# A change to a kernel

A Trainium2 kernel in Tile. Each change is traced through the code before it is run; then its result is given, and at the end why.

## The reference

~~~python
import jax, jax.numpy as jnp
from jax import lax
import numpy as np
D_MODEL = 1024
BATCH = 1
SEQ = 512
DEPTH = 2
N_A_LAYERS = DEPTH // 2
N_B_LAYERS = DEPTH - N_A_LAYERS
HG_EXPAND = 128
HG_HEADS = D_MODEL // HG_EXPAND
HG_DV = D_MODEL // HG_HEADS
HG_CHUNK = 32
ATT_HEAD_DIM = 64
ATT_Q_HEADS = D_MODEL // ATT_HEAD_DIM
ATT_KV_HEADS = 2
ATT_GROUP = ATT_Q_HEADS // ATT_KV_HEADS
WINDOW = 128
D_FF = 2816
CONV_WIDTH = 3
EPS = 1e-6
kernel_name = 'yoco_hgrn2_swa_sink_alibi_convffn'
F32 = jnp.float32
def rms_norm(x, g):
    xf = x.astype(F32)
    xf = xf * lax.rsqrt(jnp.mean(xf * xf, axis=-1, keepdims=True) + EPS)
    return (xf * g.astype(F32)).astype(x.dtype)
def alibi_slopes(n_heads):
    return jnp.asarray(2.0 ** (-8.0 * np.arange(1, n_heads + 1) / n_heads), F32)
def hgrn2_chunked(q, k, v, logf):
    b_, s_, h_, dk = q.shape
    dv = v.shape[-1]
    n_chunks = s_ // HG_CHUNK
    def to_chunks(t):
        return t.reshape(b_, n_chunks, HG_CHUNK, h_, t.shape[-1]).transpose(1, 0, 3, 2, 4)
    qc, kc, vc, gc = to_chunks(q), to_chunks(k), to_chunks(v), to_chunks(logf)
    causal = jnp.tril(jnp.ones((HG_CHUNK, HG_CHUNK), bool))[:, :, None]
    def step(state, inp):
        qb, kb, vb, gb = inp
        cum = jnp.cumsum(gb, axis=2)
        o_inter = jnp.einsum('bhtk,bhkv->bhtv', qb * jnp.exp(cum), state)
        rel = cum[:, :, :, None, :] - cum[:, :, None, :, :]
        decay = jnp.exp(jnp.where(causal, rel, -jnp.inf))
        scores = jnp.einsum('bhtk,bhsk,bhtsk->bhts', qb, kb, decay)
        o_intra = jnp.einsum('bhts,bhsv->bhtv', scores, vb)
        last = cum[:, :, -1:, :]
        new_state = (jnp.exp(last[:, :, 0, :])[..., None] * state
                     + jnp.einsum('bhsk,bhsv->bhkv', kb * jnp.exp(last - cum), vb))
        return new_state, o_inter + o_intra
    s0 = jnp.zeros((b_, h_, dk, dv), F32)
    _, o = lax.scan(step, s0, (qc, kc, vc, gc))
    return o.transpose(1, 0, 3, 2, 4).reshape(b_, s_, h_, dv)
def hgrn2_mixer(x, w_in, lower_bound, out_norm, w_out):
    b_, s_, _ = x.shape
    q, f, i, g = jnp.split(x @ w_in, 4, axis=-1)
    q = jax.nn.silu(q.astype(F32)) * HG_EXPAND ** -0.5
    forget = lower_bound + (1.0 - lower_bound) * jax.nn.sigmoid(f.astype(F32))
    logf = jnp.log(forget)
    k = 1.0 - forget
    heads = lambda t: t.reshape(b_, s_, HG_HEADS, -1)
    o = hgrn2_chunked(heads(q), heads(k), heads(i.astype(F32)), heads(logf))
    o = rms_norm(o, out_norm) * jax.nn.silu(heads(g.astype(F32)))
    return o.reshape(b_, s_, D_MODEL).astype(x.dtype) @ w_out
def shared_kv(h, kv_norm, w_kv):
    b_, s_, _ = h.shape
    k, v = jnp.split(rms_norm(h, kv_norm) @ w_kv, 2, axis=-1)
    return (k.reshape(b_, s_, ATT_KV_HEADS, ATT_HEAD_DIM),
            v.reshape(b_, s_, ATT_KV_HEADS, ATT_HEAD_DIM))
def swa_sink_attention(x, k, v, w_q, sinks, w_o):
    b_, s_, _ = x.shape
    nb = s_ // WINDOW
    q = (x @ w_q).reshape(b_, nb, WINDOW, ATT_KV_HEADS, ATT_GROUP, ATT_HEAD_DIM)
    def band(t):
        tb = t.reshape(b_, nb, WINDOW, ATT_KV_HEADS, ATT_HEAD_DIM)
        prev = jnp.pad(tb[:, :-1], ((0, 0), (1, 0), (0, 0), (0, 0), (0, 0)))
        return jnp.concatenate([prev, tb], axis=2)
    kb, vb = band(k), band(v)
    scores = jnp.einsum('bnqkgd,bnskd->bnkgqs', q.astype(F32), kb.astype(F32)) * ATT_HEAD_DIM ** -0.5
    q_idx = jnp.arange(WINDOW)[:, None] + WINDOW
    k_idx = jnp.arange(2 * WINDOW)[None, :]
    dist = q_idx - k_idx
    key_abs = (jnp.arange(nb) * WINDOW)[:, None] + jnp.arange(2 * WINDOW)[None, :] - WINDOW
    valid = ((dist >= 0) & (dist < WINDOW))[None] & (key_abs >= 0)[:, None, :]
    slopes = alibi_slopes(ATT_Q_HEADS).reshape(ATT_KV_HEADS, ATT_GROUP)
    scores = scores - slopes[:, :, None, None] * dist.astype(F32)
    scores = jnp.where(valid[None, :, None, None], scores, -jnp.inf)
    sink = sinks.astype(F32).reshape(ATT_KV_HEADS, ATT_GROUP)[None, None, :, :, None, None]
    m = jnp.maximum(jnp.max(scores, axis=-1, keepdims=True), sink)
    e = jnp.exp(scores - m)
    probs = e / (jnp.sum(e, axis=-1, keepdims=True) + jnp.exp(sink - m))
    out = jnp.einsum('bnkgqs,bnskd->bnqkgd', probs, vb.astype(F32))
    return out.reshape(b_, s_, ATT_Q_HEADS * ATT_HEAD_DIM).astype(x.dtype) @ w_o
def conv_ffn(x, w_up, conv_w, conv_b, w_down):
    s_ = x.shape[1]
    gate, val = jnp.split(x @ w_up, 2, axis=-1)
    gp = jnp.pad(gate, ((0, 0), (CONV_WIDTH - 1, 0), (0, 0)))
    conv = conv_b
    for j in range(CONV_WIDTH):
        conv = conv + conv_w[j] * gp[:, j:j + s_]
    return (jax.nn.silu(conv) * val) @ w_down
def setup_inputs(seed: int = 0) -> dict:
    key = jax.random.key(seed)
    ks = jax.random.split(key, 18)
    D = D_MODEL
    HQD = ATT_Q_HEADS * ATT_HEAD_DIM
    KVD = ATT_KV_HEADS * ATT_HEAD_DIM
    def w(k, shape, fan_in):
        return jax.random.normal(k, shape, F32) * fan_in ** -0.5
    def gain(k, shape):
        return 1.0 + 0.02 * jax.random.normal(k, shape, F32)
    return {
        'x': jax.random.normal(ks[0], (BATCH, SEQ, D), F32),
        'hg_norm': gain(ks[1], (N_A_LAYERS, D)),
        'hg_w_in': w(ks[2], (N_A_LAYERS, D, 4 * D), D),
        'hg_lb_logits': 0.1 * jax.random.normal(ks[3], (N_A_LAYERS + 1, D), F32),
        'hg_out_norm': gain(ks[4], (N_A_LAYERS, HG_DV)),
        'hg_w_out': w(ks[5], (N_A_LAYERS, D, D), D),
        'kv_norm': gain(ks[6], (D,)),
        'w_kv': w(ks[7], (D, 2 * KVD), D),
        'attn_norm': gain(ks[8], (N_B_LAYERS, D)),
        'attn_w_q': w(ks[9], (N_B_LAYERS, D, HQD), D),
        'attn_sinks': 0.5 * jax.random.normal(ks[10], (N_B_LAYERS, ATT_Q_HEADS), F32),
        'attn_w_o': w(ks[11], (N_B_LAYERS, HQD, D), HQD),
        'ffn_norm': gain(ks[12], (DEPTH, D)),
        'ffn_w_up': w(ks[13], (DEPTH, D, 2 * D_FF), D),
        'ffn_conv_w': w(ks[14], (DEPTH, CONV_WIDTH, D_FF), CONV_WIDTH),
        'ffn_conv_b': 0.02 * jax.random.normal(ks[15], (DEPTH, D_FF), F32),
        'ffn_w_down': w(ks[16], (DEPTH, D_FF, D), D_FF),
        'final_norm': gain(ks[17], (D,)),
    }
def reference(x, hg_norm, hg_w_in, hg_lb_logits, hg_out_norm, hg_w_out, kv_norm, w_kv,
              attn_norm, attn_w_q, attn_sinks, attn_w_o, ffn_norm, ffn_w_up, ffn_conv_w,
              ffn_conv_b, ffn_w_down, final_norm):
    lower_bounds = jnp.cumsum(jax.nn.softmax(hg_lb_logits.astype(F32), axis=0), axis=0)
    h = x
    k_sh, v_sh = None, None
    for layer in range(DEPTH):
        if layer < N_A_LAYERS:
            a = layer
            h = h + hgrn2_mixer(rms_norm(h, hg_norm[a]), hg_w_in[a], lower_bounds[a],
                                hg_out_norm[a], hg_w_out[a])
        else:
            bi = layer - N_A_LAYERS
            if bi == 0:
                k_sh, v_sh = shared_kv(h, kv_norm, w_kv)
            h = h + swa_sink_attention(rms_norm(h, attn_norm[bi]), k_sh, v_sh,
                                       attn_w_q[bi], attn_sinks[bi], attn_w_o[bi])
        h = h + conv_ffn(rms_norm(h, ffn_norm[layer]), ffn_w_up[layer], ffn_conv_w[layer],
                         ffn_conv_b[layer], ffn_w_down[layer])
    return rms_norm(h, final_norm)
_drawn_inputs = setup_inputs
def setup_inputs(seed=0):
    import zlib
    import numpy as np
    out = dict(_drawn_inputs(seed))
    spreads = {}
    factors = {'hg_norm': 2.838,
     'hg_lb_logits': 6.956,
     'hg_out_norm': 4.387,
     'kv_norm': 8.0,
     'attn_norm': 8.0,
     'attn_sinks': 89.925,
     'ffn_norm': 3.058,
     'ffn_conv_b': 4.302,
     'final_norm': 23.687}
    for name, (base, spread) in spreads.items():
        noise = np.random.default_rng([zlib.crc32(name.encode()), seed]).standard_normal(out[name].shape)
        drawn = base * np.exp(spread * noise) if base else spread * noise
        out[name] = __import__('jax').numpy.asarray(drawn.astype(out[name].dtype))
    for name, factor in factors.items():
        out[name] = (out[name] * factor).astype(out[name].dtype)
    return out
~~~

## The kernel

This version passes the check below.

~~~python
from contextlib import ExitStack
import numpy as np
import concourse.bass as bass
import concourse.tile as tile
from concourse import mybir
from concourse._compat import with_exitstack
F32 = mybir.dt.float32
F32R = mybir.dt.float32r
U8 = mybir.dt.uint8
AF = mybir.ActivationFunctionType
ALU = mybir.AluOpType
P = 128
D = 1024
S = 512
KT = D // P
NT = S // P
HEADS = 8
FF = 2816
FT = FF // P
EPS = 1e-6
QH = 16
HD = 64
BIG = 3.0e38
SLOPES = [float(np.float32(2.0 ** (-8.0 * (i + 1) / QH))) for i in range(QH)]
MASKS = ((1, 2, 0, 1), (2, 4, 0, 2), (4, 8, 2, 4), (4, 8, 0, 2), (8, 16, 0, 8), (16, 32, 8, 16),
         (16, 32, 0, 8))
V_HG, V_KV, V_AT, V_F0, V_F1, V_FIN, V_LB0, V_LB1 = (8 * i for i in range(8))
V_ON = 64
V_CW = 65
V_CB = V_CW + 2 * 3 * FT
V_SK = V_CB + 2 * FT
NV = V_SK + QH
WARM = 10
C_ID = 0
C_ONE = C_ID + P
C_DIST = C_ONE + P
NCON = C_DIST + 2 * P
@with_exitstack
def trunk(ctx: ExitStack, tc: tile.TileContext, xT, vec, w_qf, w_ig, w_ho, w_kv, w_q, w_o,
          w_up, w_dn, con, msk, out):
    nc = tc.nc
    V, A, G, PE = nc.vector, nc.scalar, nc.gpsimd, nc.tensor
    cpool = ctx.enter_context(tc.tile_pool(name="cpool", bufs=1))
    act = ctx.enter_context(tc.tile_pool(name="act", bufs=40))
    tmp = ctx.enter_context(tc.tile_pool(name="tmp", bufs=2))
    wraw = ctx.enter_context(tc.tile_pool(name="wraw", bufs=4))
    wsp = ctx.enter_context(tc.tile_pool(name="wsp", bufs=3))
    small = ctx.enter_context(tc.tile_pool(name="small", bufs=4))
    psm = ctx.enter_context(tc.tile_pool(name="psm", bufs=2, space=bass.MemoryType.PSUM))
    psa = ctx.enter_context(tc.tile_pool(name="psa", bufs=2, space=bass.MemoryType.PSUM))
    count = [0]
    def nm(s):
        count[0] += 1
        return f"{s}_{count[0]}"
    def slot(dt=F32):
        return act.tile([P, S], dt, tag="a", name=nm("a"))
    def work(tag, shape=(P, S), bufs=2, dt=F32):
        return tmp.tile(list(shape), dt, tag=tag, name=nm(tag), bufs=bufs)
    def mm_bank():
        return psm.tile([P, S], F32, tag="mm", name=nm("mm"))
    def bk_bank():
        return psm.tile([P, S], F32, tag="bk", name=nm("bk"))
    turn = [0]
    def any_bank():
        turn[0] += 1
        return mm_bank() if turn[0] % 2 else bk_bank()
    def aux_pair():
        return psa.tile([P, NT, 256], F32, tag="ax", name=nm("ax"))
    def aux_bank():
        return aux_pair()[:, 0:2].rearrange("p a b -> p (a b)")
    def weights(src, n, parts=1, before=lambda i: None):
        raw = wraw.tile([P, 1024], F32, tag="raw", name=nm("raw"))
        hi = wsp.tile([P, 1024], F32R, tag="whi", name=nm("whi"))
        lo = wsp.tile([P, 1024], F32R, tag="wlo", name=nm("wlo"))
        for i in range(parts):
            c = slice(i * n // parts, (i + 1) * n // parts)
            before(i)
            nc.sync.dma_start(raw[:, c], src[:, c])
            A.copy(hi[:, c], raw[:, c])
            V.tensor_tensor(lo[:, c], raw[:, c], hi[:, c].bitcast(F32), op=ALU.subtract)
        return hi, lo
    def three(ps, ah, al, bh, bl, first, last):
        PE.matmul(ps, ah, bh, start=first, stop=False)
        PE.matmul(ps, ah, bl, start=False, stop=False)
        PE.matmul(ps, al, bh, start=False, stop=last)
    h = cpool.tile([P, KT, S], F32, name="h")
    vecs = cpool.tile([P, NV], F32, name="vecs")
    cons = cpool.tile([P, NCON], F32, name="cons")
    masks = cpool.tile([P, len(MASKS), NT, 64], U8, name="masks")
    nc.sync.dma_start(vecs, vec)
    ident = cons[:, C_ID:C_ID + P]
    ones = cons[:, C_ONE:C_ONE + P]
    distm = cons[:, C_DIST:C_DIST + 2 * P]
    nhalf = cpool.tile([P, 4], F32, name="nhalf")
    G.memset(nhalf, -0.5)
    wz = work("qr", dt=F32R)
    G.memset(wz.bitcast(F32), 0.0)
    wp = mm_bank()
    for i in range(WARM):
        PE.matmul(wp, wz[:, 0:P], wz, start=True, stop=True)
    def col(c):
        return vecs[:, c:c + 1]
    class Norm:
        def __init__(self, gains):
            self.gains = gains
            self.xs = [[] for _ in gains]
            self.acc = None
        def feed(self, k, square=True):
            for i, g in enumerate(self.gains):
                hg = col(g + k)
                xh, xl = slot(F32R), slot(F32R)
                A.activation(xh, h[:, k], AF.Identity, scale=hg)
                V.scalar_tensor_tensor(xl, h[:, k], hg, xh.bitcast(F32), op0=ALU.mult,
                                       op1=ALU.subtract)
                self.xs[i].append((xh, xl))
            if square:
                self.square(k)
        def square(self, k):
            sq = work("acc", bufs=1) if k == 0 else work("kst")
            A.activation(sq, h[:, k], AF.Square)
            if k == 0:
                self.acc = sq
            else:
                G.tensor_tensor(self.acc, self.acc, sq, op=ALU.add)
        def early_square(self, k):
            if k < 4:
                sq = work("acc", bufs=1) if k == 0 else work("kst")
                G.tensor_tensor(sq, h[:, k], h[:, k], op=ALU.mult)
                if k == 0:
                    self.acc = sq
                else:
                    G.tensor_tensor(self.acc, self.acc, sq, op=ALU.add)
                return
            sq = work("state")
            A.activation(sq, h[:, k], AF.Square)
            if k == 4:
                self.late = sq
            else:
                V.tensor_tensor(self.late, self.late, sq, op=ALU.add)
            if k == KT - 1:
                V.tensor_tensor(self.acc, self.acc, self.late, op=ALU.add)
        def stats(self):
            ms = aux_bank()
            for t in range(NT):
                ts = slice(t * P, (t + 1) * P)
                PE.matmul(ms[:, t:t + 1], self.acc[:, ts], ones[:, 0:1], start=True, stop=True)
            var = small.tile([P, NT], F32, tag="var", name=nm("var"))
            V.tensor_scalar(var, ms[:, 0:NT], 1.0 / D, EPS, op0=ALU.mult, op1=ALU.add)
            self.tok = small.tile([P, NT], F32, tag="rtok", name=nm("rtok"), bufs=2)
            G.tensor_tensor(self.tok, var, nhalf, op=ALU.pow)
            dg = work("kst")
            for t in range(NT):
                V.tensor_scalar(dg[:, t * P:(t + 1) * P], ident, self.tok[:, t:t + 1], None,
                                op0=ALU.mult)
            ps = aux_bank()
            PE.matmul(ps, ones, dg, start=True, stop=True)
            self.bc = work("rbc")
            A.copy(self.bc, ps)
    def residual(ps, m, norm):
        V.tensor_tensor(h[:, m], h[:, m], ps, op=ALU.add)
        if norm is not None:
            norm.feed(m)
    def project(ps, src, xs, n=KT, first=True, last=True):
        hi, lo = weights(src, n * P)
        for k in range(n):
            ks = slice(k * P, (k + 1) * P)
            three(ps, hi[:, ks], lo[:, ks], *xs[k], first and k == 0, last and k == n - 1)
    norm = Norm([V_HG])
    lbe = small.tile([P, 2, HEADS], F32, tag="lbe", name="lbe", bufs=1)
    lbm = small.tile([P, HEADS], F32, tag="lbm", name="lbm", bufs=1)
    lb = small.tile([P, HEADS], F32, tag="lb", name="lb", bufs=1)
    omlb = small.tile([P, HEADS], F32, tag="omlb", name="omlb", bufs=1)
    def setup():
        mraw = work("qp", (P, S), 4)[:, 0:len(MASKS) * 64].rearrange("p (l t) -> p l t", t=64)
        nc.sync.dma_start(mraw, msk)
        for c in range(NT):
            V.tensor_copy(masks[:, :, c], mraw)
        l0, l1 = vecs[:, V_LB0:V_LB0 + 8], vecs[:, V_LB1:V_LB1 + 8]
        V.tensor_tensor(lbm, l0, l1, op=ALU.max)
        V.tensor_tensor(lbe[:, 0], l0, lbm, op=ALU.subtract)
        V.tensor_tensor(lbe[:, 1], l1, lbm, op=ALU.subtract)
        A.activation(lbe, lbe, AF.Exp)
        V.tensor_tensor(lbm, lbe[:, 0], lbe[:, 1], op=ALU.add)
        V.reciprocal(lbm, lbm)
        V.tensor_tensor(lb, lbe[:, 0], lbm, op=ALU.mult)
        V.tensor_scalar(omlb, lb, -1.0, 1.0, op0=ALU.mult, op1=ALU.add)
    def token_major(grp, gate, first=False):
        banks = [mm_bank().rearrange("p (t c) -> p t c", t=2) for _ in range(2)]
        for q in range(2):
            def arrive(i):
                if first:
                    k = 4 * q + i
                    nc.sync.dma_start(h[:, k], xT[:, k])
                    norm.feed(k, False)
                    if k < 4:
                        norm.early_square(k)
            hi, lo = weights(w_ig[grp * 2 + q], 1024, 4 if first else 1, arrive)
            if first and q == 1:
                nc.sync.dma_start(cons, con)
                for k in range(4, KT):
                    norm.early_square(k)
            for kk in range(4):
                k = 4 * q + kk
                xh, xl = norm.xs[0][k]
                ws = slice(kk * 256, (kk + 1) * 256)
                for t in range(NT):
                    ts = slice(t * P, (t + 1) * P)
                    ps = banks[t // 2][:, t % 2]
                    for i, (x, w) in enumerate(((xh, hi), (xh, lo), (xl, hi))):
                        PE.matmul(ps, x[:, ts], w[:, ws], start=k == 0 and t % 2 == 0 and i == 0,
                                  stop=k == KT - 1 and t % 2 == 1 and i == 2,
                                  skip_group_check=True)
        res = [slot().rearrange("p (t c) -> p t c", t=2) for _ in range(2)]
        if first:
            return lambda: token_out(res, banks, gate)
        return token_out(res, banks, gate)
    def token_out(res, banks, gate):
        for t in range(NT):
            r, ps = res[t // 2][:, t % 2], banks[t // 2][:, t % 2]
            rt = norm.tok[:, t:t + 1]
            if gate:
                sg = work("sgt", (P, 256))
                A.activation(sg, ps, AF.Sigmoid, scale=rt)
                V.scalar_tensor_tensor(r, ps, rt, sg, op0=ALU.mult, op1=ALU.mult)
            else:
                A.activation(r, ps, AF.Identity, scale=rt)
        return res
    def head_project(hd):
        if hd == 0:
            pair = aux_pair().rearrange("p (i a) b -> p i (a b)", i=2)
            psq, psf = pair[:, 0], pair[:, 1]
        else:
            psq, psf = mm_bank(), mm_bank()
        project(psq, w_qf[2 * hd], norm.xs[0])
        if hd == 0:
            norm.stats()
            vt[0] = vt[0]()
            setup()
        project(psf, w_qf[2 * hd + 1], norm.xs[0])
        qr, fr = work("qr"), work("fr")
        V.tensor_tensor(qr, psq, norm.bc, op=ALU.mult)
        V.tensor_tensor(fr, psf, norm.bc, op=ALU.mult)
        sq = work("sg")
        A.activation(sq, qr, AF.Sigmoid)
        A.activation(fr, fr, AF.Sigmoid)
        mv = work("mva", (P, NT, 192))
        chunks = lambda ap: ap.rearrange("p (c t) -> p c t", c=NT)
        G.tensor_tensor(mv[:, :, 0:P], chunks(qr), chunks(sq), op=ALU.mult)
        V.tensor_scalar(fr, fr, omlb[:, hd:hd + 1], lb[:, hd:hd + 1], op0=ALU.mult, op1=ALU.add)
        return mv, fr
    def front(hd, mv, f):
        ks = work("ks", (P, S), 4)
        qp = work("qp", (P, S), 4)
        st = work("st", (P, NT, P))
        stf = st.rearrange("p c t -> p (c t)")
        V.tensor_scalar(ks, f, -1.0, 1.0, op0=ALU.mult, op1=ALU.add)
        V.tensor_tensor(qp.rearrange("p (c t) -> p c t", c=NT), mv[:, :, 0:P],
                        f.rearrange("p (c t) -> p c t", c=NT), op=ALU.mult)
        def side(ap, b, odd):
            return ap.rearrange("p (n two b) -> p n two b", two=2, b=b)[:, :, odd]
        def packed(ap, i, b):
            return ap[:, :, i * 64:(i + 1) * 64].rearrange("p c (n b) -> p c n b", b=b)
        def chunked(ap):
            return ap.rearrange("p (c n) b -> p c n b", c=NT)
        def scores(width):
            ps = aux_pair()
            for c in range(NT):
                PE.matmul(ps[:, c, 0:width], ks[:, c * P:(c + 1) * P], mv[:, c, 0:width],
                          start=True, stop=True)
            return ps
        def merge(ps, i, b, m):
            V.copy_predicated(chunked(side(stf, b, 1)),
                              masks[:, m].rearrange("p c (n b) -> p c n b", b=b),
                              packed(ps, i, b))
        def total(n, tot, i):
            return tot[:, i::2].unsqueeze(2).broadcast_to([P, n, S // (2 * n)])
        def advance_q(b, tot):
            x = side(qp, b, 1)
            V.tensor_tensor(x, x, total(S // (2 * b), tot, 0), op=ALU.mult)
        def advance_k(b, tot):
            x = side(ks, b, 0)
            V.tensor_tensor(x, x, total(S // (2 * b), tot, 1), op=ALU.mult)
        def double(b, tot):
            n = S // (2 * b)
            nt = (work("tot", (P, 256), 4) if b < 64 else
                  small.tile([P, NT], F32, tag="dec", name=nm("dec")))
            V.tensor_tensor(nt[:, 0:n], tot[:, 0::2], tot[:, 1::2], op=ALU.mult)
            return nt[:, 0:n]
        A.copy(packed(mv[:, :, P:], 0, 1), chunked(side(qp, 1, 1)))
        ps = scores(192)
        advance_q(1, f)
        tot = double(1, f)
        advance_k(1, f)
        V.tensor_tensor(st, ps[:, :, 0:P], ident.unsqueeze(1).broadcast_to([P, NT, P]),
                        op=ALU.mult)
        merge(ps[:, :, P:], 0, 1, 0)
        for m, b in ((1, 2), (4, 8)):
            mv = work("mvb", (P, NT, 192))
            A.copy(packed(mv, 0, b), chunked(side(qp, b, 1)))
            advance_q(b, tot)
            tot2 = double(b, tot)
            A.copy(packed(mv, 1, 2 * b), chunked(side(qp, 2 * b, 1)))
            n4 = S // (4 * b)
            V.tensor_tensor(packed(mv, 2, 2 * b), chunked(side(qp, 2 * b, 1)),
                            chunked(tot[:, 1::4].unsqueeze(2).broadcast_to([P, n4, 2 * b])),
                            op=ALU.mult)
            ps = scores(192)
            advance_q(2 * b, tot2)
            advance_k(b, tot)
            advance_k(2 * b, tot2)
            tot = double(2 * b, tot2)
            merge(ps, 0, b, m)
            merge(ps, 1, 2 * b, m + 1)
            merge(ps, 2, 2 * b, m + 2)
        for b in (32, 64):
            ps = aux_bank()
            for i in range(64 // b):
                r = slice(2 * b * i, 2 * b * i + b)
                for c in range(NT):
                    o = c * P + 2 * b * i
                    PE.matmul(ps[r, c * b:(c + 1) * b], ks[:, o:o + b], qp[:, o + b:o + 2 * b],
                              start=True, stop=True)
                A.copy(st[r, :, 2 * b * i + b:2 * b * (i + 1)],
                       ps[r, 0:NT * b].rearrange("p (c b) -> p c b", c=NT))
            advance_q(b, tot)
            advance_k(b, tot)
            tot = double(b, tot)
        return ks, qp, st, tot
    def back(hd, parts, vt, gs):
        ks, qp, st, tot = parts
        hs = slice((hd % 2) * P, (hd % 2 + 1) * P)
        v = [vt[c // 2][:, c % 2, hs] for c in range(NT)]
        gate = [gs[c // 2][:, c % 2, hs] for c in range(NT)]
        cols = [slice(c * P, (c + 1) * P) for c in range(NT)]
        pt = bk_bank()
        for c in range(NT - 1):
            PE.transpose(pt[:, cols[c]], ks[:, cols[c]], ident)
        kst = work("kst")
        A.copy(kst[:, 0:3 * P], pt[:, 0:3 * P])
        po = bk_bank()
        for c in range(NT):
            PE.matmul(po[:, cols[c]], st[:, c], v[c], start=c == 0, stop=False,
                      skip_group_check=True)
        pk = bk_bank()
        for c in range(NT - 1):
            PE.matmul(pk[:, cols[c]], kst[:, cols[c]], v[c], start=True, stop=True)
        state = work("state")
        V.tensor_copy(state[:, 0:P], pk[:, 0:P])
        for c in range(1, NT - 1):
            V.scalar_tensor_tensor(state[:, cols[c]], state[:, cols[c - 1]], tot[:, c:c + 1],
                                   pk[:, cols[c]], op0=ALU.mult, op1=ALU.add)
        for c in range(1, NT):
            PE.matmul(po[:, cols[c]], qp[:, cols[c]], state[:, cols[c - 1]], start=False,
                      stop=c == NT - 1, skip_group_check=True)
        ss = small.tile([P, NT], F32, tag="ss", name=nm("ss"))
        sq = work("kst")
        for c in range(NT):
            A.activation(sq[:, cols[c]], po[:, cols[c]], AF.Square, accum_out=ss[:, c:c + 1])
        G.tensor_scalar(ss, ss, 1.0 / P, EPS * P, op0=ALU.mult, op1=ALU.add)
        rc = small.tile([P, NT], F32, tag="rc", name=nm("rc"))
        G.tensor_tensor(rc, ss, nhalf, op=ALU.pow)
        y = work("kst")
        for c in range(NT):
            V.scalar_tensor_tensor(y[:, cols[c]], po[:, cols[c]], rc[:, c:c + 1], gate[c],
                                   op0=ALU.mult, op1=ALU.mult)
        py = bk_bank()
        for c in range(NT):
            PE.transpose(py[:, cols[c]], y[:, cols[c]], ident)
        oh, ol = slot(F32R), slot(F32R)
        A.activation(oh, py, AF.Identity, scale=col(V_ON))
        V.scalar_tensor_tensor(ol, py, col(V_ON), oh.bitcast(F32), op0=ALU.mult,
                               op1=ALU.subtract)
        return oh, ol
    mixed, vt, gs, done = [], {}, {}, {}
    vt[0] = token_major(0, False, True)
    for hd in range(HEADS + 1):
        if hd < HEADS:
            qf = head_project(hd)
        grp = (hd + 1) // 2
        if hd % 2 == 0 and hd < HEADS:
            gs[grp] = token_major(4 + grp, True)
        elif hd % 2 and grp < 4:
            vt[grp] = token_major(grp, False)
        if hd < HEADS:
            done[hd] = front(hd, *qf)
        if hd:
            mixed.append(back(hd - 1, done[hd - 1], vt[(hd - 1) // 2], gs[(hd - 1) // 2]))
    def out_project(w, xs, nxt, groups):
        piece, m0 = 0, 0
        for banks in groups:
            n = len(banks)
            nk = 8 // n
            for p in range(n):
                hi, lo = weights(w[piece], 1024)
                piece += 1
                for kk in range(nk):
                    k = p * nk + kk
                    for i, ps in enumerate(banks):
                        ws = slice((kk * n + i) * P, (kk * n + i + 1) * P)
                        three(ps, hi[:, ws], lo[:, ws], *xs[k], k == 0, k == KT - 1)
            for i, ps in enumerate(banks):
                residual(ps, m0 + i, nxt)
            m0 += n
        for m in range(m0, KT):
            ps = any_bank()
            project(ps, w[m], xs)
            residual(ps, m, nxt)
    def aux_two():
        pair = aux_pair().rearrange("p (i a) b -> p i (a b)", i=2)
        return [pair[:, 0], pair[:, 1]]
    def hidden(l, j, norm):
        xs = norm.xs[0]
        pg, pv = any_bank(), any_bank()
        project(pg, w_up[l, 2 * j], xs)
        if j == 0:
            norm.stats()
        project(pv, w_up[l, 2 * j + 1], xs)
        gp = work("ks", (P, S + 2), 4)
        G.memset(gp[:, 0:2], 0.0)
        V.tensor_tensor(gp[:, 2:S + 2], pg, norm.bc, op=ALU.mult)
        cw = [col(V_CW + (l * 3 + i) * FT + j) for i in range(3)]
        c = work("qp", (P, S), 4)
        V.tensor_scalar(c, gp[:, 0:S], cw[0], col(V_CB + l * FT + j), op0=ALU.mult, op1=ALU.add)
        for i in (1, 2):
            V.scalar_tensor_tensor(c, gp[:, i:S + i], cw[i], c, op0=ALU.mult, op1=ALU.add)
        A.activation(c, c, AF.Silu)
        G.tensor_tensor(c, c, norm.bc, op=ALU.mult)
        V.tensor_tensor(c, pv, c, op=ALU.mult)
        uh, ul = slot(F32R), slot(F32R)
        A.copy(uh, c)
        V.tensor_tensor(ul, c, uh.bitcast(F32), op=ALU.subtract)
        return uh, ul
    def up(l, norm, j0, j1):
        return [hidden(l, j, norm) for j in range(j0, j1)]
    def down(l, hid, j0, nxt=None):
        n = len(hid)
        cut = n if n * P <= 1024 else (n + 1) // 2
        for m in range(KT):
            ps = any_bank()
            for a, b in ((0, cut), (cut, n)):
                if a < b:
                    project(ps, w_dn[l, m, :, (j0 + a) * P:(j0 + b) * P], hid[a:b], b - a,
                            a == 0, b == n)
            residual(ps, m, nxt)
    def down_out(l, hid, j0):
        n = len(hid) * P
        ws = []
        for m in range(KT):
            raw = wraw.tile([P, 1024], F32, tag="raw", name=nm("raw"))
            nc.sync.dma_start(raw[:, 0:n], w_dn[l, m, :, j0 * P:j0 * P + n])
            hi, lo = slot(F32R), slot(F32R)
            A.copy(hi[:, 0:n], raw[:, 0:n])
            V.tensor_tensor(lo[:, 0:n], raw[:, 0:n], hi[:, 0:n].bitcast(F32), op=ALU.subtract)
            ws.append((hi, lo))
        T = S // 2
        nt = T // P
        def feature(m, ts, st):
            hi, lo = ws[m]
            ps = any_bank()[:, 0:T]
            for k, (uh, ul) in enumerate(hid):
                ks = slice(k * P, (k + 1) * P)
                three(ps, hi[:, ks], lo[:, ks], uh[:, ts], ul[:, ts], k == 0, k == len(hid) - 1)
            hm = h[:, m, ts]
            V.tensor_tensor(hm, hm, ps, op=ALU.add)
            sq = work("kst" if m else st["tag"])[:, 0:T]
            A.activation(sq, hm, AF.Square)
            if m % 2 == 0:
                st["y"].append(slot().rearrange("p (i t) -> p i t", i=2))
            A.activation(st["y"][-1][:, m % 2], hm, AF.Identity, scale=col(V_FIN + m))
            if m == 0:
                st["acc"] = sq
            elif m < KT - 1:
                V.tensor_tensor(st["acc"], st["acc"], sq, op=ALU.add)
            st["last"] = sq
        def variance(st):
            ms = aux_bank()
            for t in range(nt):
                for i, x in enumerate((st["acc"], st["last"])):
                    PE.matmul(ms[:, t:t + 1], x[:, t * P:(t + 1) * P], ones[:, 0:1],
                              start=i == 0, stop=i == 1)
            var = small.tile([P, NT], F32, tag="var", name=nm("var"))
            V.tensor_scalar(var[:, 0:nt], ms[:, 0:nt], 1.0 / D, EPS, op0=ALU.mult, op1=ALU.add)
            G.tensor_tensor(var[:, 0:nt], var[:, 0:nt], nhalf[:, 0:nt], op=ALU.pow)
            st["dg"] = work("sg")[:, 0:T]
            for t in range(nt):
                V.tensor_scalar(st["dg"][:, t * P:(t + 1) * P], ident, var[:, t:t + 1], None,
                                op0=ALU.mult)
        def emit(ts, st):
            pb = aux_bank()[:, 0:T]
            PE.matmul(pb, ones, st["dg"], start=True, stop=True)
            bc = work("rbc")[:, 0:T]
            A.copy(bc, pb)
            for i, y in enumerate(st["y"]):
                eng, by = (G, bc) if i == 1 else (V, pb)
                eng.tensor_tensor(y, y, by.unsqueeze(1).broadcast_to([P, 2, T]), op=ALU.mult)
            for i in (0, 2, 1, 3):
                (nc.sync if i % 2 else A).dma_start(out[:, 2 * i:2 * i + 2, ts], st["y"][i])
        spans = [slice(0, T), slice(T, S)]
        first, second = {"y": [], "tag": "qr"}, {"y": [], "tag": "state"}
        for m in range(KT):
            feature(m, spans[0], first)
        for m in range(KT):
            feature(m, spans[1], second)
            if m == 1:
                variance(first)
            if m == 4:
                emit(spans[0], first)
        variance(second)
        emit(spans[1], second)
    nf = Norm([V_F0])
    out_project(w_ho, mixed, nf, ([mm_bank(), mm_bank()] + aux_two(), aux_two()))
    na = Norm([V_KV, V_AT])
    down(0, up(0, nf, 0, 11), 0)
    down(0, up(0, nf, 11, FT), 11, na)
    pk = any_bank()
    project(pk, w_kv[0], na.xs[0])
    na.stats()
    kf = work("fr")
    V.tensor_tensor(kf, pk, na.bc, op=ALU.mult)
    k_hi, k_lo, v_hi, v_lo = ([slot(F32R) for _ in range(2)] for _ in range(4))
    halves = [slice(0, HD), slice(HD, P)]
    for g in range(2):
        src = kf[halves[g]]
        own, other = halves[g], halves[1 - g]
        A.copy(k_hi[g][own], src)
        A.copy(k_hi[g][other], src)
        for dst in (own, other):
            V.tensor_tensor(k_lo[g][dst], src, k_hi[g][own].bitcast(F32), op=ALU.subtract)
    pv = any_bank()
    project(pv, w_kv[1], na.xs[0])
    vf = work("fr")
    V.tensor_tensor(vf, pv, na.bc, op=ALU.mult)
    for g in range(2):
        for x in (v_hi[g], v_lo[g]):
            G.memset(x.bitcast(F32), 0.0)
    pt = any_bank()
    for t in range(NT):
        ts = slice(t * P, (t + 1) * P)
        PE.transpose(pt[:, ts], vf[:, ts], ident)
    heads = lambda ap, g: ap.rearrange("p (t d) -> p t d", t=NT)[:, :, g * HD:(g + 1) * HD]
    for g in range(2):
        A.copy(heads(v_hi[g], g), heads(pt, g))
        V.tensor_tensor(heads(v_lo[g], g), heads(pt, g), heads(v_hi[g], g).bitcast(F32),
                        op=ALU.subtract)
    spans = [(n, P if n == 0 else 2 * P) for n in range(NT)]
    def queries(j, qs):
        pq = mm_bank()
        hi, lo = weights(w_q[j], 1024)
        for k in range(KT):
            ks = slice(k * P, (k + 1) * P)
            three(pq, hi[:, ks], lo[:, ks], *na.xs[1][k], k == 0, k == KT - 1)
            if k % 2 and k < KT - 1:
                yield
        qf = work("qr")
        V.scalar_tensor_tensor(qf, pq, HD ** -0.5, na.bc, op0=ALU.mult, op1=ALU.mult)
        qs += [work("sg", dt=F32R), work("state", dt=F32R)]
        for g in range(2):
            own, other = halves[g], halves[1 - g]
            A.copy(qs[g][own], qf[own])
            V.tensor_tensor(qs[g][other], qf[own], qs[g][own].bitcast(F32), op=ALU.subtract)
        yield
    class Rows:
        def __init__(self, j, g, qs):
            self.hd, self.g, self.qs = j + 8 * g, g, qs
            self.e = [work("ks", (P, 2, 2 * P), 4), work("qp", (P, 2, 2 * P), 4)]
        def span(self, n, w):
            return self.e[n // 2][:, n % 2, 2 * P - w:]
        def scores(self):
            self.bias = work("tot", (P, 2 * P), 4)
            G.tensor_scalar(self.bias, distm, -SLOPES[self.hd], 0.0, op0=ALU.mult, op1=ALU.add)
            self.sc = aux_pair()
            for n, w in spans:
                keys = slice((n + 1) * P - w, (n + 1) * P)
                for i, k in enumerate((k_hi[self.g], k_lo[self.g])):
                    PE.matmul(self.sc[:, n, 0:w], self.qs[self.g][:, n * P:(n + 1) * P],
                              k[:, keys], start=i == 0, stop=i == 1)
        def softmax(self):
            mx, den, es = (small.tile([P, NT], F32, tag=t, name=nm(t))
                           for t in ("mx", "den", "es"))
            sink = col(V_SK + self.hd)
            for n, w in spans:
                V.tensor_tensor_reduce(self.span(n, w), self.sc[:, n, 0:w],
                                       self.bias[:, 2 * P - w:], 1.0, -BIG, ALU.add, ALU.max,
                                       mx[:, n:n + 1])
            V.tensor_scalar(mx, mx, sink, -1.0, op0=ALU.max, op1=ALU.mult)
            A.activation(es, mx, AF.Exp, bias=sink)
            for n, w in spans:
                x = self.span(n, w)
                A.activation(x, x, AF.Exp, bias=mx[:, n:n + 1], accum_out=den[:, n:n + 1])
            V.tensor_tensor(den, den, es, op=ALU.add)
            V.reciprocal(den, den)
            for n, w in spans:
                x = self.span(n, w)
                G.tensor_scalar(x, x, den[:, n:n + 1], 0.0, op0=ALU.mult, op1=ALU.add)
        def turn(self, i):
            pt = bk_bank()
            width = (4 - i) * P
            for u in range(4 - i):
                n = 2 * i + (u + 1) // 2
                src = self.e[n // 2][:, n % 2, P:] if u % 2 == 0 else self.e[n // 2][:, n % 2, 0:P]
                PE.transpose(pt[:, u * P:(u + 1) * P], src, ident)
            eh = work("st" if i == 0 else "kst", dt=F32R)
            el = work("mva" if i == 0 else "fr", dt=F32R)
            A.copy(eh[:, 0:width], pt[:, 0:width])
            V.tensor_tensor(el[:, 0:width], pt[:, 0:width], eh[:, 0:width].bitcast(F32),
                            op=ALU.subtract)
            return eh, el
        def values(self, po, i, eh, el):
            vh, vl = v_hi[self.g], v_lo[self.g]
            for kb in range(2):
                b = 2 * i + kb
                w = P if b == NT - 1 else 2 * P
                src = slice(kb * 2 * P, kb * 2 * P + w)
                ws = slice(b * P, (b + 1) * P)
                for n3, (v, x) in enumerate(((vh, eh), (vh, el), (vl, eh))):
                    PE.matmul(po[:, b * P:b * P + w], v[:, ws], x[:, src],
                              start=self.g == 0 and b == 0 and n3 == 0,
                              stop=self.g == 1 and b == NT - 1 and n3 == 2,
                              skip_group_check=True)
    def step(gen):
        next(gen, None)
    def attend(rows, nxt, gen):
        a, b = rows
        for r in nxt:
            r.scores()
        step(gen)
        po = mm_bank()
        a0 = a.turn(0)
        a1 = a.turn(1)
        for r in nxt[:1]:
            r.softmax()
        step(gen)
        b0 = b.turn(0)
        a.values(po, 0, *a0)
        for r in nxt[1:]:
            r.softmax()
        step(gen)
        b1 = b.turn(1)
        a.values(po, 1, *a1)
        step(gen)
        b.values(po, 0, *b0)
        b.values(po, 1, *b1)
        oh, ol = slot(F32R), slot(F32R)
        A.copy(oh, po)
        V.tensor_tensor(ol, po, oh.bitcast(F32), op=ALU.subtract)
        return oh, ol
    mixed = []
    qs = [[] for _ in range(KT)]
    for j in range(2):
        for _ in queries(j, qs[j]):
            pass
    rows = [Rows(0, g, qs[0]) for g in range(2)]
    for r in rows:
        r.scores()
        r.softmax()
    for j in range(KT):
        gen = queries(j + 2, qs[j + 2]) if j + 2 < KT else iter(())
        nxt = [Rows(j + 1, g, qs[j + 1]) for g in range(2)] if j + 1 < KT else []
        mixed.append(attend(rows, nxt, gen))
        rows = nxt
    nf = Norm([V_F1])
    out_project(w_o, mixed, nf, (aux_two() + aux_two(), [mm_bank(), mm_bank()]))
    down(1, up(1, nf, 0, 10), 0)
    hid = [up(1, nf, 10, 18), up(1, nf, 18, FT)]
    down(1, hid[0], 10)
    down_out(1, hid[1], 18)
def _pieces(w):
    k, n = w.shape
    return np.ascontiguousarray(
        w.reshape(k // P, P, n // P, P).transpose(2, 1, 0, 3).reshape(n // P, P, k))
def _out_pieces(w):
    t = w.reshape(KT, P, D)
    a = t[:, :, :512].reshape(4, 2, P, 512).transpose(0, 2, 1, 3).reshape(4, P, D)
    b = t[:, :, 512:768].reshape(2, 4, P, 256).transpose(0, 2, 1, 3).reshape(2, P, D)
    return np.concatenate([a, b, _pieces(w)[6:]])
def _constants():
    con = np.zeros((P, NCON), np.float32)
    con[:, C_ID:C_ID + P] = np.eye(P, dtype=np.float32)
    con[:, C_ONE:C_ONE + P] = 1.0
    dist = np.arange(P)[:, None] + P - np.arange(2 * P)[None, :]
    con[:, C_DIST:] = np.where((dist >= 0) & (dist < P), dist, BIG)
    msk = np.zeros((P, len(MASKS), 64), np.float32)
    s = np.arange(P)[:, None]
    t = np.arange(64)[None, :]
    for i, (b, b2, lo, hi) in enumerate(MASKS):
        msk[:, i] = (s // b2 == t // b) & (s % b2 >= lo) & (s % b2 < hi)
    return con, msk
def _layout(x, hg_norm, hg_w_in, hg_lb_logits, hg_out_norm, hg_w_out, kv_norm, w_kv, attn_norm,
            attn_w_q, attn_sinks, attn_w_o, ffn_norm, ffn_w_up, ffn_conv_w, ffn_conv_b,
            ffn_w_down, final_norm):
    cols = lambda v: v.reshape(-1, P).T
    vec = np.concatenate(
        [cols(hg_norm[0]), cols(kv_norm), cols(attn_norm[0]), cols(ffn_norm[0]),
         cols(ffn_norm[1]), cols(final_norm), cols(hg_lb_logits[0]), cols(hg_lb_logits[1]),
         cols(hg_out_norm[0]), cols(ffn_conv_w.reshape(-1)), cols(ffn_conv_b.reshape(-1)),
         np.broadcast_to(attn_sinks[0][None, :], (P, QH))], axis=1)
    w_in = hg_w_in[0]
    qf = np.stack([_pieces(w_in[:, :D]), _pieces(w_in[:, D:2 * D])], axis=1).reshape(16, P, D)
    ig = (w_in[:, 2 * D:].reshape(2, 4, P, 8, 256).transpose(3, 0, 2, 1, 4).reshape(16, P, 1024))
    perm = np.concatenate([np.r_[j * HD:(j + 1) * HD, (j + 8) * HD:(j + 9) * HD]
                           for j in range(8)])
    up = [np.stack([_pieces(w[:, :FF]), _pieces(w[:, FF:])], axis=1).reshape(2 * FT, P, D)
          for w in ffn_w_up]
    dn = [_pieces(w) for w in ffn_w_down]
    con, msk = _constants()
    arrays = dict(
        xT=x[0].T.reshape(KT, P, S).transpose(1, 0, 2), vec=vec, w_qf=qf, w_ig=ig,
        w_ho=_out_pieces(hg_w_out[0]), w_kv=_pieces(w_kv), w_q=_pieces(attn_w_q[0][:, perm]),
        w_o=_out_pieces(attn_w_o[0][perm]), w_up=np.stack(up), w_dn=np.stack(dn), con=con, msk=msk)
    return {k: np.ascontiguousarray(v) for k, v in arrays.items()}
def kernel(**inputs):
    import concourse.bacc as bacc
    from concourse.bass_utils import run_bass_kernel_spmd
    arrays = _layout(**{k: np.asarray(v) for k, v in inputs.items()})
    nc = bacc.Bacc("TRN2", target_bir_lowering=False, num_devices=1)
    args = {k: nc.dram_tensor(f"in_{k}_dram", a.shape, mybir.dt.from_np(a.dtype),
                              kind="ExternalInput").ap() for k, a in arrays.items()}
    out = nc.dram_tensor("out_0_dram", (P, KT, S), F32, kind="ExternalOutput").ap()
    with tile.TileContext(nc) as tc:
        trunk(tc, out=out, **args)
    r = run_bass_kernel_spmd(nc, [{f"in_{k}_dram": a for k, a in arrays.items()}], core_ids=[0])
    got = r.results[0]["out_0_dram"]
    return np.ascontiguousarray(got.transpose(1, 0, 2).reshape(D, S).T)[None]
~~~

## The check

Each version is built for the chip and then run in the instruction-level simulator with its race detector on. The run must end, and the outputs must be finite and agree with the reference within bounds. A version can fail by a data race, a semaphore race, a deadlock, NaN or inf, wrong values, a read of memory that it has not written, or a refusal by the build. The simulator fills memory that was never written with NaN and refuses most reads of bytes that still belong to an earlier tile. Tile gives a tile its slot at its first write; tiles of one tag take their slots in the order in which the code first writes them, while other ready work may be reordered; a deadlock over slots is found when the kernel is built. The race detector takes semaphore waits and drains, with what follows from them, as order. Queue order serves between TensorE's matmuls and transposes, except in the row-tile case below; on another engine it does not order a compute instruction's write after an earlier compute instruction's read, whatever the distance. It also counts as data races, when nothing orders them, two engines on one PSUM bank and 32-partition quadrant, reads included; two matmuls from different row tiles of one tiling mode into one bank and quadrant; and two Pool instructions in which different Q7 cores both read or both write the same 16 partitions, the cores being counted from each operand's start partition. A wait on an engine's compute instruction covers its earlier compute instructions. Most reads of SBUF or PSUM bytes last written under another tensor's name are refused, padding included.

## Change 1, to the kernel above

~~~diff
--- before.py
+++ after.py
@@ -225,7 +225,7 @@
             else:
                 A.activation(r, ps, AF.Identity, scale=rt)
         return res
-    def head_project(hd):
+    def head_project(hd, between):
         if hd == 0:
             pair = aux_pair().rearrange("p (i a) b -> p i (a b)", i=2)
             psq, psf = pair[:, 0], pair[:, 1]
@@ -236,6 +236,7 @@
             norm.stats()
             vt[0] = vt[0]()
             setup()
+        between()
         project(psf, w_qf[2 * hd + 1], norm.xs[0])
         qr, fr = work("qr"), work("fr")
         V.tensor_tensor(qr, psq, norm.bc, op=ALU.mult)
@@ -363,9 +364,12 @@
         for c in range(NT):
             V.scalar_tensor_tensor(y[:, cols[c]], po[:, cols[c]], rc[:, c:c + 1], gate[c],
                                    op0=ALU.mult, op1=ALU.mult)
+        return y
+    def finish(y):
         py = bk_bank()
         for c in range(NT):
-            PE.transpose(py[:, cols[c]], y[:, cols[c]], ident)
+            cs = slice(c * P, (c + 1) * P)
+            PE.transpose(py[:, cs], y[:, cs], ident)
         oh, ol = slot(F32R), slot(F32R)
         A.activation(oh, py, AF.Identity, scale=col(V_ON))
         V.scalar_tensor_tensor(ol, py, col(V_ON), oh.bitcast(F32), op0=ALU.mult,
@@ -373,9 +377,13 @@
         return oh, ol
     mixed, vt, gs, done = [], {}, {}, {}
     vt[0] = token_major(0, False, True)
+    ys = []
+    def flush():
+        while ys:
+            mixed.append(finish(ys.pop()))
     for hd in range(HEADS + 1):
         if hd < HEADS:
-            qf = head_project(hd)
+            qf = head_project(hd, flush)
         grp = (hd + 1) // 2
         if hd % 2 == 0 and hd < HEADS:
             gs[grp] = token_major(4 + grp, True)
@@ -384,7 +392,9 @@
         if hd < HEADS:
             done[hd] = front(hd, *qf)
         if hd:
-            mixed.append(back(hd - 1, done[hd - 1], vt[(hd - 1) // 2], gs[(hd - 1) // 2]))
+            ys.append(back(hd - 1, done[hd - 1], vt[(hd - 1) // 2], gs[(hd - 1) // 2]))
+        if hd == HEADS:
+            flush()
     def out_project(w, xs, nxt, groups):
         piece, m0 = 0, 0
         for banks in groups:
~~~

### Trace

1. The diff, hunk by hunk.
- `head_project(hd, between)` takes a callable.
- `between()` runs after the q projection into `psq` and before the f projection into `psf`.
- `back` now stops at `return y`. `finish(y)` takes over the four transposes into a `bk` bank (`py`) and the `oh`, `ol` slots of tag `a`. It uses a local `cs` in place of `cols[c]`.
- A list `ys` and a `flush` that runs `while ys: mixed.append(finish(ys.pop()))` are added. `head_project(hd, flush)` passes it in.
- The loop's tail appends `back(...)` to `ys` and calls `flush()` when `hd == HEADS`.

2. Names and operands in `finish`. `cs` is `slice(c*P,(c+1)*P)`, the same range as `cols[c]`. `ident`, `col`, `slot` and `bk_bank` belong to the enclosing `trunk`. The transpose reads fp32 SBUF and writes fp32 PSUM, 128 columns per block and 512 fp32 in all, which is one 2 KiB bank. `A.activation` and `V.scalar_tensor_tensor` keep their operands, with one PSUM tensor input each. All operands stay legal.

3. When each `y` is finished, run by hand.
- hd=0: `head_project(0, flush)` finds `ys` empty. There is no back.
- hd=1: `ys` is empty in the projection; at the end `back(0)` gives `ys=[y0]`.
- hd=2: the flush in `head_project` pops y0, so `mixed=[0]`. At the end `ys=[y1]`.
- hd=5: the flush pops y3, so `mixed=[0,1,2,3]`. At the end `ys=[y4]`.
- hd=7: the flush pops y5, so `mixed` has heads 0..5. `back(6)` gives `ys=[y6]`.
- hd=8: `if hd < HEADS:` skips `head_project`, so no flush runs. `back(7)` gives `ys=[y6, y7]`, and then the final `flush()` runs.
Only at hd=8 are two entries pending. That raises two questions: storage for y6 across `back(7)`, and the order of the pops.

4. Storage in the steady iterations. `y = work("kst")` has two slots. Between `back(hd-1)` and the next flush, the code runs `weights`, six products per k into `psq`, and for hd=0 only `norm.stats()` with its `dg = work("kst")`. At hd=0 no y exists. `front` and `token_major` use no `kst`, and they run after the flush anyway. So no `kst` tile is first written while a y waits, for hd=2..7.

5. Storage at hd=8: can `back(7)` get its three `kst` tiles while y6 is held? y6's readers are the transposes of `finish(y6)`, traced after `back(7)`. That leaves one slot for `kst`, `sq` and `y7` in turn.
- `kst` is last read by the `pk` matmuls.
- `sq` is written by Square from `po`. The last `po` matmuls need `state`, which needs `pk`, which needs `kst`; so `kst` is already finished.
- `y7` needs `rc`, which needs `ss`, which comes from the `sq` activations; `sq` has no other reader.
Each can take the same slot after the former one, provided slots come from whatever is free and not from a fixed rotation. With fixed rotation, `sq` would want y6's slot and never get it.

6. Which allocation holds? The passing code answers in `early_square`: `self.late = sq` keeps the k=4 tile of tag `state`, with two slots, while k=5, 6 and 7 each take a new `state` tile that is added into `late`. Under fixed rotation k=6 would need the slot of `late`, which is still read by the k=6 and k=7 adds, and the build would stop. It builds, so a free slot is used regardless of index. The same then applies to y6, and the suspected deadlock does not form.

7. PSUM at the moved transposes. In `head_project(hd)` for hd>=2 `psq` and `psf` are both `mm` banks and `finish` takes a `bk` bank. The order of `bk` tiles stays pt, po, pk, py, pt and so on through hd=7. At hd=8 it is pt, po, pk, then py for the first pop and py for the second. `po` is released by the y7 writes and `pk` by the state update; the first py is released by `oh` and `ol`. None waits on something later. Two live tiles never share a bank, and `psq` sits in another bank than `py`, so TensorE writing `psq` or `psf` while ScalarE and VectorE read `py` brings no collision. ScalarE and VectorE both read `py`, as both engines did before; Tile's bank tracking serializes two engines on one bank of a tensor.

8. Slots of tag `a`. `finish(y_{hd-2})` is placed before `token_major` of iteration hd, and nothing of tag `a` lies between its old and new place. The order is unchanged up to hd=7. At the end the live tiles are, even with the 16 of `norm.xs` still counted, up to 16 of `mixed`, 2 of `vt[3]` and 2 of `gs[3]`: at most 36 of 40. No new pressure arises. No SBUF tile was added.

9. The order of the pops. `ys.pop()` without an index removes the last element. With `ys=[y6, y7]` the first append is `finish(y7)` and the second is `finish(y6)`. So `mixed[6]` holds head 7's output and `mixed[7]` holds head 6's.

10. Who reads `mixed` by index? `out_project` calls `three(ps, hi[:, ws], lo[:, ws], *xs[k], ...)` with k = p*nk + kk, and `project(ps, w[m], xs)` uses `*xs[k]` with weight columns `k*P`. `_out_pieces` orders the rows of `hg_w_out` by `w.reshape(KT, P, D)`, so rows 768..895 are head 6 and 896..1023 head 7. No host permutation swaps them. The contraction therefore multiplies head 7's values by head 6's rows and the reverse, for every output m and every token.

11. Size of that error. Each head's output is normalized to unit RMS, scaled by gains near 4.4 and gated. Two of eight heads, a quarter of the mixer's contraction, meet independent random weight rows. The result is finite and of the ordinary size, but the residual stream is changed by an amount comparable with the mixer's own contribution, and everything after follows it. The final norm does not remove it.

12. Weighing. Slots, banks and ordering close in steps 4 to 8, with the `state` use in `early_square` closing the only deadlock candidate. The fault of steps 9 and 10 is certain on every schedule: the last two heads are appended in reverse. The forecast is a run that ends with finite outputs that differ clearly from the reference.

Verdict before the run: it gives wrong values (chance of passing: 2 in 100).

### Result

The version gave wrong values.

~~~text
output 0 (1, 512, 1024): relative error 1.055e+00 (under 2e-2 is asked for); farthest at (0, 25, 202): -78.68055725097656 for 40.748779296875
~~~

## Trying a fix

Steps 9 and 10 found it: at hd == 8 `ys` holds [y6, y7] and `ys.pop()` takes y7 first, so `mixed[6]` and `mixed[7]` are exchanged before `out_project`. The message's relative error 1.055e+00 against 2e-2 is that swap carried to output 0. The pops must run oldest first.

~~~diff
--- before.py
+++ after.py
@@ -381,5 +381,5 @@
     def flush():
         while ys:
-            mixed.append(finish(ys.pop()))
+            mixed.append(finish(ys.pop(0)))
     for hd in range(HEADS + 1):
         if hd < HEADS:
~~~

With `ys.pop(0)` the final flush appends head 6 and then head 7, so every `xs[k]` meets its own weight rows; earlier flushes hold one entry and are unchanged. The failing run already built and ended with the same tile counts. Only the order of the last two `finish` calls differs: y6 is now read first, which frees its `kst` slot sooner. A race that the new order of the last two `finish` calls brings is the small remaining risk. Chance of passing: 95 in 100.

The patched version passed the check.

The run confirms that taking the oldest entry first removes the wrong values; the simulator's verdict is all there is, for the patched version was not run on a chip. The patch cures the fault and gives up nothing of the deferred `finish`. The forecast's "earlier flushes hold one entry" is false for iterations 0 and 1, whose flush finds `ys` empty; it holds for 2 to 7.

## Why change 1 failed

The rule comes from the code: `list.pop()` removes the last element, while `out_project` reads its list by position. Before the change, `mixed.append(back(...))` appended each head in the iteration that called `back` for it, so list order was head order and nothing was left pending. A chip would be harmed too: the swapped pairing is fixed in the built program, so it would compute the same wrong sum (not run).

The trace in hindsight. The trace's forecast was right, and by the real cause. Step 3 decided it by listing `ys=[y6, y7]` at iteration 8; steps 9 and 10 followed the pops to the weight rows. Step 4 has two slips that do not touch the verdict. `project` runs three matmuls per k into `psq` through `three`, not six. `token_major` does write `kst` tiles in its first call, through `norm.early_square`, but no y exists then. Step 6 inferred slot choice from `self.late = sq` and the fact that the kernel builds, not from a printed rule. The first result bears out steps 5 to 8 in so far as the failing version built and ran to an output with neither deadlock nor race reported; the patched version, with the last two `finish` calls exchanged, passed as well. Step 11 gave only a rough size for the change in the residual stream; the message measures output 0 alone, so it shows a large error but does not test that "comparable".

To carry over. When a change defers work through a pending list whose results are consumed by position, count the entries at every flush, above all at the last iteration where a guarded call skips one, and check that each result lands at the position where its consumer looks for it; where the results are appended and read in the order in which they were made, that means oldest first.
